# A change to a kernel

A Trainium2 kernel in raw Bass. Each change is traced through the code before it is run; then its result is given, and at the end why.

## The inputs

From the reference program:

~~~python
D_MODEL = 2048
BATCH = 1
SEQ = 256
DEPTH = 1
POOL_WIDTH = 1024
POOL_GROUPS = 4
POOL_WINDOWS = (2, 4, 8, 16)
POOL_GROUP_DIM = POOL_WIDTH // POOL_GROUPS
CONF_WIDTH = 1024
CONF_KERNEL = 31
SCONV_WIDTH = 1024
SCONV_KERNEL = 3
N_BRANCH = 3
OFF_POOL = POOL_WIDTH
OFF_CONF = OFF_POOL + 2 * CONF_WIDTH
OFF_SCONV = OFF_CONF + 3 * SCONV_WIDTH
D_IN = OFF_SCONV + N_BRANCH * D_MODEL
D_FF = 5504
FFN_KERNEL = 3
EPS = 1e-6
DEPTH_2 = 2
GRID_W = 64
CTX_LEN = 256
HD = 64
H_A = 8
D_A = H_A * HD
H_B = 12
HKV_B = 4
D_B = H_B * HD
KV_B = HKV_B * HD
H_C = 6
NOPE_C = 128
ROPE_DIM = 64
QK_C = NOPE_C + ROPE_DIM
V_C = 128
D_C = H_C * V_C
Q_LORA = 768
KV_LORA = 512
D_MIX = D_A + D_B + D_C
N_IN = 3 * D_A + D_B + 2 * KV_B + Q_LORA + KV_LORA + ROPE_DIM + D_MIX
NA_ROWS = 8
NA_COLS = 16
SW_WINDOW = 128
SW_BLOCK = 128
Q_BLOCK = 128
ROPE_BASE = 10000.0
ADA_SCALE = 0.5
NEG_INF = -1e30
_drawn_inputs = setup_inputs
def setup_inputs(seed=0):
    out = dict(first_inputs(seed))
    for name, value in second_inputs(seed + 1).items():
        if name != "x":
            out[name + "_2"] = value
    return out
def setup_inputs(seed=0):
    import zlib
    import numpy as np
    out = dict(_drawn_inputs(seed))
    spreads = {}
    factors = {'gate_b': 8.0,
     'pool_scale': 2.673,
     'conf_conv_b': 4.894,
     'conf_ln_g': 3.374,
     'conf_ln_b': 8.0,
     'ctx_2': 3.242,
     'norm_w_2': 8.0,
     'b_ada_2': 8.0,
     'qn_a_2': 8.0,
     'kn_a_2': 8.0,
     'rpb_a_2': 8.0,
     'qn_b_2': 8.0,
     'kn_b_2': 8.0,
     'sink_b_2': 8.0,
     'qa_norm_2': 8.0,
     'kva_norm_2': 8.0,
     'w_qb_2': 4.386,
     'qn_c_2': 8.0,
     'kn_c_2': 8.0}
    for name, (base, spread) in spreads.items():
        noise = np.random.default_rng([zlib.crc32(name.encode()), seed]).standard_normal(out[name].shape)
        drawn = base * np.exp(spread * noise) if base else spread * noise
        out[name] = __import__('jax').numpy.asarray(drawn.astype(out[name].dtype))
    for name, factor in factors.items():
        out[name] = (out[name] * factor).astype(out[name].dtype)
    return out
~~~

## The kernel

This version passes the check below. Parts that the changes do not touch are left out, as marked.

~~~python
from contextlib import ExitStack
import numpy as np
import concourse.bass as bass
from concourse import mybir
F32 = mybir.dt.float32
F32R = mybir.dt.float32r
ALU = mybir.AluOpType
ACT = mybir.ActivationFunctionType
AX_X = mybir.AxisListType.X
P = 128
D = 2048
S = 256
KD = D // P
# ... lines 14 to 17 left out
BANKS = 4
S_BANK, T_BANK, O_BANK = 2, 4, 6
BIASES = 2
# ... lines 21 to 37 left out
LAYERS = 2
HD = 64
H_A, H_B, HKV_B, H_C = 8, 12, 4, 6
# ... lines 41 to 43 left out
SW_WINDOW = 128
# ... lines 45 to 47 left out
NEG = -1e30
B_ORDER = [3 * (2 * t + a) + i for t in range(2) for i in range(3) for a in range(2)]
# ... lines 50 to 53 left out
def weave(quarters, mods, before=0, lags=(0, 1, 2)):
# ... lines 55 to 102 left out
OUT_ROWS = [(j, 2 - n, half_) for some in zip(_shift, _gate) for n, j in enumerate(some) for half_ in range(2)]
# ... lines 104 to 113 left out
for _l in range(LAYERS):
    _n = Z_SPLIT[_l]
    PHASES += [(f"z{_l}", 2 * _n[0] + Z_MODS[_l], _n[0]), (f"a{_l}", 24 + row_mods(f"a{_l}"), 12), (f"za{_l}", 2 * _n[1] + row_mods(f"za{_l}"), _n[1]),
               (f"b{_l}", 20, 10), (f"zb{_l}", 2 * _n[2] + row_mods(f"zb{_l}"), _n[2]), (f"c{_l}", 22 + (2 * len(C1_ROWS) if _l else row_mods("c0")), 11), (f"kvb{_l}", 12, 12),
# ... lines 118 to 122 left out
    _q, _t = _q + _nq, _t + _nt
NQ = _q
def _banks():
    banks, free, last = [], [], {}
# ... lines 127 to 133 stand in the diff
            free.append(BANKS + last[b] + 1 if b in last else 1)
            last[b] = ts
    return banks, free
BANK, FREE = _banks()
CHUNKS = {}
for _l in range(LAYERS):
    CHUNKS.update({Q0[f"kvb{_l}"] + _i: KV_LORA // P for _i in range(12)})
    CHUNKS.update({Q0[f"qb{_l}"] + _i: Q_LORA // P for _i in range(9)})
CHUNKS.update({Q0["ffn_rest"] + 4 * FF_REST + _i: FF_REST for _i in range(16)})
def _converted():
    of = []
    for name, nq, _ in PHASES:
# ... lines 146 to 151 left out
        elif name in ROW_WEAVE or name in ("c1", "out0"):
# ... lines 153 to 157 left out
C0 = {name: next(c for c, s in enumerate(SQ) if s >= Q0[name]) for name, _, _ in PHASES}
# ... lines 159 to 184 left out
STAGES.insert(STAGES.index("out0"), "gains1")
STAGE = {name: n + 1 for n, name in enumerate(STAGES)}
# ... lines 187 to 199 left out
def build(nc, stream, xT, ctxT, params, consts, natten, out):
    c_dram = nc.dram_tensor("c_dram", (2, P * KD), F32, kind="Internal").ap()
    resid = nc.dram_tensor("resid_dram", (P, KD * 2 * S), F32, kind="Internal").ap()
    KIB = 1024
    at = {}
    top = [(nc.sbuf_base + 31) // 32 * 32]
    def region(name, size):
        at[name] = top[0]
        top[0] += (size + 31) // 32 * 32
        assert top[0] <= nc.sbuf_usable_end, (name, top[0], nc.sbuf_usable_end)
    def sb(name, shape, dt, where, off=0):
        return nc.alloc_sbuf_tensor_at(name, [P] + list(shape), dt, offset=at[where] + off)
    region("raw", SLOTS * QW * 4)
    region("whi", HI_SLOTS * QW * 4)
    region("x", KD * 2 * S * 4)
# ... lines 215 to 221 stand in the diff
    region("crow", 2 * QW * 4 - KD * 32 * 4 - PO["final_g"] * 4 // 32 * 32)
    region("params", NPARAM * 4)
    region("halves_r", P * 4)
    raw = sb("raw", [SLOTS, QW], F32, "raw")
    wlo = sb("wlo", [SLOTS, QW], F32R, "raw")
    whi = sb("whi", [HI_SLOTS, QW], F32R, "whi")
    X = sb("X", [KD, 2 * S], F32, "x")
# ... lines 229 to 232 left out
    qkv = sb("qkv", [12, 2 * S], F32, "q")
    vtok = sb("vtok", [4, 6 * P], F32, "q", 24 * KIB)
    ckvcat = sb("ckvcat", [KV_LORA // P, 4 * S], F32R, "q", 22 * KIB)
    cqk = sb("cqk", [18, 2 * S], F32, "hcat")
    cq_rst = sb("cq_rst", [2 * S], F32, "hcat", 36 * KIB)
    par = sb("par", [NPARAM], F32, "params")
    con = sb("con", [CO["invcount"]], F32, "consts")
    invcount = sb("invcount", [NCONST - CO["invcount"]], F32, "q", 36 * KIB)
    o = 0
    ada_t = sb("ada_t", [2, 96], F32, "small", o); o += 96 * 2 * 4
# ... lines 243 to 249 stand in the diff
    col_stat = sb("col_stat", [6, 8], F32, "small", o); o += 48 * 4
    row_sum = sb("row_sum", [2, 4], F32, "small", o); o += 8 * 4
    kpe_sum = sb("kpe_sum", [8], F32, "small", o)[:, 0:4]; o += 8 * 4
    qk_weight = sb("qk_weight", [8], F32, "small", o)[:, 0:1]; o += 8 * 4
    q_factor = sb("q_factor", [H_C, 4], F32, "small", o); o += 24 * 4
    q_minus = sb("q_minus", [H_C, 4], F32, "small", o); o += 24 * 4
# ... lines 256 to 282 left out
    probs = sb("probs", [2, 2, 2 * S], F32, "work", 0)
    probsT = sb("probsT", [2, 4 * P], F32, "work", 8 * KIB)
    bias = sb("bias", [BIASES, 2, S], F32, "q", 16 * KIB)
    csq = sb("csq", [4, 2 * S], F32, "q", 12 * KIB)
    def pv(name, i, n=1):
        if isinstance(i, int):
            return par[:, PO[name] + i:PO[name] + i + n]
        return par[:, bass.ds(i + PO[name], n)]
# ... lines 291 to 293 left out
    with ExitStack() as ctx:
        psum = ctx.enter_context(nc.psum_tensor("psum", [P, 8, 512], F32))
# ... lines 296 to 358 left out
        s_ready = sem("s_ready")
        max_ready = sem("max_ready")
# ... lines 361 to 363 left out
        pt_ready = sem("pt_ready")
# ... lines 365 to 376 left out
        ycat_lo = sem("ycat_lo")
# ... lines 378 to 398 left out
        def job(name, srcs, n, width, scale=(), cat=(), after=None, roped=False, eps=EPS, at_=None, pairs=None):
            nonlocal src_no, cat_no, pair_no
            jobs.append(dict(name=name, srcs=srcs, n=n, width=width, scale=scale, cat=cat, after=after,
                             roped=roped, no=len(jobs), src0=src_no, cat0=cat_no, eps=eps, at=at_, pairs=pairs,
# ... lines 403 to 405 left out
            pair_no += KD // 2 if pairs else 0
# ... lines 407 to 420 left out
            return cq_rst[p0:p1, 0:w] if jobs[j]["name"] == "cq" else rst[p0:p1, j % 2, 0:w]
        def sum_of(j):
            if jobs[j]["at"]:
                c = jobs[j]["at"][0]
                return psum[:, 7, c:c + S]
# ... lines 426 to 432 stand in the diff
        group("ln", lambda: job("ln", [whole(ln_sum[:, 1, :])], BR, S, at_=(0, rst[:, 1, 0:S])))
        group("norm2", lambda: running("norm2", racc[:, 0, 0:S], 0, rst[:, 0, 0:S]))
        group("hc0", lambda: running("hc0", racc[:, 0, S:2 * S], S, rst[:, 0, S:2 * S], (0, 1)))
        group("hx0", lambda: running("hx0", racc[:, 1, 0:S], 0, rst[:, 1, 0:S], (0, 0), EPS * EPS))
# ... lines 437 to 439 left out
        QROPE, KN, KR = 6, 9, 15
        def layer_jobs(l):
# ... lines 442 to 444 left out
            def heads(base, count, pname, width, roped):
                for k in range(count):
                    ap = qkv[:, base + k, 0:width]
                    job(pname, [(ap, halves, 0, P)], HD, width, scale=[(ap, pv(pname, l), 0, P)], roped=roped)
# ... lines 449 to 456 left out
            def lora(name, base, count, pname, cat, first):
                w = chunks_w(l) if name == "cq" else 2 * S
                srcs = [whole(qkv[:, base + k, 0:w]) for k in range(count)]
                pieces = [(qkv[:, base + k, 0:w], [(0, w, pv(pname, count * l + k), None)], cat, first + k)
# ... lines 461 to 478 left out
        def projections(name, l):
# ... lines 480 to 493 left out
            if name in "ab":
                nt = 12 if name == "a" else 10
# ... lines 496 to 502 left out
            else:
# ... lines 504 to 509 left out
                k0, v0, q0_ = 11, 17, 23
# ... lines 511 to 544 left out
            for u in items:
                items[u].sort(key=lambda it: order.index(it[0]))
# ... lines 547 to 550 left out
        for l in range(LAYERS):
            w_ = chunks_w(l)
            csqs.append(dict(l=l, src=qkv[:, 10, :], sel=halves[:, 0:1], col=24, width=2 * S, group=0, tile=4, psum=False))
            for h in range(H_C):
                csqs.append(dict(l=l, src=cqk[:, KN + h, :], sel=ones[:, 0:1], col=4 * (h % 2), width=2 * S, group=h // 2,
                                 tile=11 + h, psum=False))
            for i in range(9):
                t, m = i // 3, i % 3
                if m == 0:
                    csqs.append(dict(l=l, src=psum[:, BANK[T0[f"qb{l}"] + i], 0:w_], sel=halves[:, 0::HD],
                                     col=40, width=w_, group=3 + t, tile=23 + i, psum=True))
                else:
                    csqs.append(dict(l=l, src=cqk[:, 2 * t + m - 1, 0:w_], sel=ones[:, 0:1], col=32 + 4 * (m - 1), width=w_,
# ... lines 564 to 569 left out
        tiles_of_c = [projections("c", l)[0] for l in range(LAYERS)]
        def copied(first, t):
            return first + t + 1 + BANKS
        pairs, PAIRS_OF = [], {}
        biases = []
        def pair_of(l, kind, c, qt):
# ... lines 576 to 612 stand in the diff
            assert len(at) == n + 2 and max(at) < slots
            z0 = sum(Z_SPLIT[l][:"ab".index(kind) + 1])
            for s, p in at.items():
                assert p < 2 or pairs[PAIRS_OF[f"{kind}{l}"][p - 2]]["c"] + (0 if kind == "a" else 4) < z0 + (s - 2) // 4
            return at
        PIECE = {"pooled": 0, "sconv": 8, "acc": 16, "ffn": 32}
        XT = {"wo": 0, "ffn": KD, "out0": 2 * KD, "out1": 3 * KD + 1}
        RS = {"ln": 0, "wo": KB, "ctx": KB + KD, "ffn": KB + 2 * KD, "out0": KB + 3 * KD}
        SIG = {"conf": 0, "sconv": 8, "br_c": 16, "br_a": 32, "br_b": 48, "ffn": 64, "z0": 64 + FF_CH, "z1": 64 + FF_CH + KD}
        Z_TILE = [[(name, t) for name, n in zip((f"z{l}", f"za{l}", f"zb{l}"), Z_SPLIT[l]) for t in range(n)]
                  for l in range(LAYERS)]
# ... lines 624 to 629 left out
        def _(sp):
            def x_piece(i):
                n = KD // X_PIECES
                sp.dma_start(X[:, n * i:n * i + n, 0:S], xT[:, n * i:n * i + n, :]).then_inc(x_in[i], 16)
# ... lines 634 to 674 left out
            for a, b in done:
                sp.wait_ge(x_tile, XT["out1"] + b)
                sp.dma_start(out[:, a:b, :], X[:, a:b, 0:S]).then_inc(out_done, 16)
            sp.wait_ge(out_done, 16 * len(done))
        @block.scalar
        def _(act):
            def hi(c, d=0):
# ... lines 682 to 688 left out
                act.activation(whi[:, c % HI_SLOTS, 0:n], raw[:, slot, 0:n], ACT.Copy).then_inc(hi_ready, 1)
# ... lines 690 to 694 left out
            def squares(j, a, b):
                J = jobs[j]
                if J["name"] in SPLIT:
# ... lines 698 to 701 left out
                    act.activation(sq_hi[:, i + 1, 0:J["width"]], sq[:, i, 0:J["width"]], ACT.Copy).then_inc(sq_split, 1)
# ... lines 703 to 732 left out
            def piece(n, nb, cat, k, c0):
                act.wait_ge(piece_ready, n + nb + 1)
                act.activation(pick(cat, k, c0, c0 + S), tmp[:, n % 2, 0:S], ACT.Copy).then_inc(piece_hi, 1)
            def of_tile(func, dst, bank, s, d, no, nb, bias=0.0, width=S, scale=1.0, c0=0, done=sig_ready):
                act.wait_ge(weights_used, s + d + SLOTS + 1)
                act.wait_ge(sig_used, no + nb + 1)
                act.activation(dst[:, no % 2, 0:width], psum[:, bank, c0:c0 + width], func, bias=bias,
                               scale=scale).then_inc(done, 1)
# ... lines 741 to 744 left out
            def pair(j, m):
# ... lines 746 to 749 left out
                for i in range(2):
                    k = 2 * m + i
                    act.activation(hfull[:, n % 2, i, :], scaled[:, n % 2, i, :], ACT.Identity,
                                   scale=gain[:, k, c:c + 1], bias=ada_t[:, c, 48 * l + k:48 * l + k + 1])
                act.drain()
                act.activation(hcat[:, 2 * m:2 * m + 2, S * c:S * c + S], hfull[:, n % 2, :, :],
                               ACT.Copy).then_inc(h_hi, 1)
# ... lines 757 to 759 left out
            for i in range(X_PIECES):
                n = KD // X_PIECES
                act.wait_ge(x_in[i], 16)
                for k in range(n * i, n * i + n):
                    act.activation(hcat[:, k, S:2 * S], X[:, k, 0:S], ACT.Identity,
                                   scale=pv("norm1_g", k)).then_inc(xg_hi, 1)
# ... lines 766 to 775 left out
            act.activation(halves_r[:, :], halves, ACT.Copy).then_inc(halves_in, 1)
            def conf(i):
                for k in range(8):
                    if not (isinstance(i, int) and k + AHEAD < FRONT):
                        hi(C0["conf"] + k + AHEAD, 8 * i)
                    if k % 2 == 1:
                        act.wait_ge(h1_tmp, 4 * i + (k // 2 + 1))
                        act.activation(pick(hcat, 4 * i + k // 2, 0, S), tmp[:, k // 2 % 2, 0:S],
                                       ACT.Copy).then_inc(h1_hi, 1)
# ... lines 785 to 792 left out
            for k in range(16):
                hi(C0["pool"] + k + AHEAD)
                if k % 2 == 1:
# ... lines 796 to 799 left out
                    act.activation(pool_input(t)[:, PADW:], psum[:, (T0["pool"] + t) % BANKS, 0:S],
                                   ACT.Copy).then_inc(pool_copied, 1)
# ... lines 802 to 817 left out
            for k in range(2):
                hi(C0["mix"] + k + AHEAD)
                act.wait_ge(weights_used, Q0["mix"] + k + SLOTS + 1)
                for m in range(4):
                    t = 4 * k + m
                    act.activation(hcat[:, KB + t, S:2 * S], psum[:, BANK[T0["mix"] + t], 0:S], ACT.Identity,
                                   scale=pv("pool_scale", t)).then_inc(mixed_hi, 1)
            def branch(name, r):
                def body(i):
                    for k in range(24):
                        s, d = Q0[name] + k, 24 * i
                        hi(C0[name] + k + AHEAD, d)
                        if k % 3 == 1:
                            t = k // 3
                            of_tile(ACT.Identity, right, (T0[name] + 2 * t) % BANKS, s, d, SIG[name] + t, 8 * i,
                                    bias=pv("gate_b", 8 * i + (KD * r + t)), c0=S, done=right_ready)
# ... lines 834 to 848 left out
            def ln_at(t):
# ... lines 850 to 857 left out
                elif t in (10, 11):
                    for k in four:
                        act.wait_ge(ln_ready, k + 1)
                        act.activation(glu[:, k, :], conv[:, k, :], ACT.Sigmoid, bias=pv("ln_b", k)).then_inc(ln_act, 1)
                elif t in (12, 13):
                    for k in four:
                        act.wait_ge(ln_ready, KB + k + 1)
                        act.activation(thirdcat[:, k, 0:S], conv[:, k, :], ACT.Copy).then_inc(ln_act, 1)
# ... lines 866 to 868 left out
            def y_hi(l, g):
# ... lines 870 to 874 left out
                act.activation(hcat[:, at:at + b - a, 0:chunks_w(l)], X[:, a:b, 0:chunks_w(l)], ACT.Copy).then_inc(ycat_hi, 1)
# ... lines 876 to 880 left out
            def wo(i):
                for k in range(8):
                    hi(C0["wo"] + k + AHEAD, 8 * i)
                    if k % 2 == 1:
# ... lines 885 to 887 left out
                        act.activation(pick(hcat, 4 * i + t, 0, S), pick(X, 4 * i + t, 0, S), ACT.Identity,
                                       scale=pv("norm2_g", 4 * i + t)).then_inc(norm2_hi, 1)
                        square(RS["wo"] + t, t % 2, d, [lambda: pick(X, 4 * i + t, 0, S)], [1.0])
            repeat(act, 4, wo)
            def ffn(weave_, c0, cb, n, g=0, at_=None, wide=None):
                for t, e in enumerate(weave_):
                    if wide is not None and 0 < t <= 2 * n:
                        ts = T0["ffn"] + 32 * wide + t - 1
                        act.wait_ge(weights_used, SQ[c0 + weave_[t - 1]["cpos"] + 1] + SLOTS + 1)
                        act.wait_ge(psum_free, BANKS + ts - 1)
                        act.activation(tmp[:, (t - 1) % 2, S:2 * S], psum[:, BANK[ts], S:2 * S], ACT.Copy).then_inc(up_right, 1)
# ... lines 899 to 936 left out
            def norm_extra(t):
                k = t - 2
                if 0 <= k < KD:
                    act.wait_ge(h2_tmp, k + 1)
                    act.activation(hcat[:, k, S:2 * S], h2_stage(k), ACT.Copy).then_inc(h2_hi, 1)
# ... lines 942 to 958 left out
            def for_heads(todo, first, l):
                for it in sorted(todo, key=lambda it: it[0] not in ("sq", "csq")):
# ... lines 961 to 976 left out
                    elif it[0] == "vt":
                        n = it[1]
                        act.wait_ge(vt_ready, n + 1)
                        act.activation(vtok[:, :, vts[n][1]:vts[n][1] + P],
                                       psum[:, 7, :].rearrange("p (t c) -> p t c", t=4),
                                       ACT.Copy).then_inc(vt_used, 1)
                    elif it[0] == "cat" and it[2] < len(jobs[it[1]]["cat"]):
                        cat_hi_part(jobs[it[1]], it[2])
                    elif it[0] == "sq":
                        act.wait_ge(psum_free, copied(first, it[4]))
# ... lines 987 to 1013 stand in the diff
                        width=chunks_w(l), scale=0.5)
            def z_beside(kind, l, carry):
                name, us = f"z{kind}{l}", PAIRS_OF[f"{kind}{l}"]
                at = beside(kind, l)
                z0 = sum(Z_SPLIT[l][:"ab".index(kind) + 1])
                n = Z_SPLIT[l]["ab".index(kind) + 1]
# ... lines 1020 to 1032 left out
            for l in range(LAYERS):
# ... lines 1034 to 1039 left out
                for m in range(KD // 2):
                    pair(JOBS_OF[f"hx{l}"][0], m)
                    if l and m == 1:
                        act.wait_ge(x_tile, XT["out0"] + KD + 1)
                        act.wait_ge(rsq_used, RS["out0"] + KD + 1)
# ... lines 1045 to 1073 left out
                for t, e in enumerate(OUT_WEAVE):
                    for k in range(2 if t < KD - 1 else 1):
                        hi(C0["out0"] + 2 * t + k + AHEAD)
                    act.wait_ge(x_tile, XT["out0"] + t + 1)
                    act.wait_ge(rsq_used, RS["out0"] + t + 1)
# ... lines 1079 to 1083 left out
        def _(vec):
# ... lines 1085 to 1088 left out
            def lo(c, d=0, dc=None):
# ... lines 1090 to 1093 left out
                vec.wait_ge(hi_ready, c + (d if dc is None else dc) + 1)
# ... lines 1095 to 1173 left out
            vec.sem_inc(psum_free, BANKS)
# ... lines 1175 to 1192 left out
            def conf(i):
                for k in range(8):
                    s, d = Q0["conf"] + k, 8 * i
                    ps = psum[:, (T0["conf"] + k // 2) % BANKS, 0:S]
# ... lines 1197 to 1206 left out
                    elif k % 4 == 1:
                        tile_done(s, d)
                        vec.tensor_tensor(half[:, 1, :], ps, rst_of(norm1), ALU.mult).then_inc(psum_free, 1)
                    else:
                        tile_done(s, d)
                        vec.tensor_tensor(half[:, 0, :], ps, rst_of(norm1), ALU.mult).then_inc(psum_free, 1)
# ... lines 1213 to 1442 left out
            vec.tensor_scalar(sinks[:, :], pv("sink", 0, LAYERS * H_B), -1.0, None, ALU.mult)
# ... lines 1444 to 1543 left out
            def gate0_products(name, e, out):
                for pos, a in e["mods"]:
# ... lines 1546 to 1549 left out
                    for c in range(2):
                        start = gate0_half[:, c, t:t + 1] if half_ else pv("b_ada", j)
                        total = ada_t[:, c, j:j + 1] if half_ else gate0_half[:, c, t:t + 1]
# ... lines 1553 to 1556 left out
            def gate1_products(e):
                for pos, a in e["mods"]:
# ... lines 1559 to 1563 left out
                    total = ada_t[:, 0, j:j + 1] if half_ else gate_half[:, 0, t:t + 1]
                    fence()
                    vec.tensor_tensor_reduce(psum[:, 6:8, :].rearrange("p b c -> p (b c)"), raw[:, s % SLOTS, :],
                                             crow1[:, QW * half_:QW * half_ + QW], 1.0, start, ALU.mult, ALU.add,
                                             total).then_inc(gate1_mods, 1)
# ... lines 1569 to 1573 left out
            def projected(name, l):
                tiles_, items = projections(name, l)
                for u, (s, nq) in enumerate(t[0:2] for t in tiles_):
# ... lines 1577 to 1592 left out
                    ps = psum[:, BANK[T0[f"{name}{l}"] + u], 0:w]
                    if name == "c" and u >= 23 and (u - 23) % 3 == 0:
                        vec.wait_ge(csq_ready, CSQS * l + 7 + u - 23 + 1)
                        vec.tensor_scalar(dst[:, j, 0:w], ps, pv("qn_cr", l), None, ALU.mult).then_inc(psum_free, 1)
                    else:
                        vec.tensor_copy(dst[:, j, 0:w], ps).then_inc(psum_free, 1)
# ... lines 1599 to 1601 left out
            def for_heads(todo, l):
                lows = [it[1] for it in todo if it[0] == "sqlo"]
                fins = [it for it in todo if it[0] == "fin"]
                for it in todo:
# ... lines 1606 to 1609 left out
                    elif it[0] == "kpe":
                        vec.tensor_tensor(qk_weight, pv("kn_cn", l), pv("qn_cn", l), ALU.mult)
                        vec.tensor_scalar(cqk[:, KR, :], qkv[:, 10, :], pv("kn_cr", l), None, ALU.mult)
                    elif it[0] == "rope":
# ... lines 1614 to 1629 left out
                        if r in ROPES_OF[f"kpe{l}"]:
                            for c in (1, 2):
                                vec.tensor_copy(cqk[:, KR + c, :], cqk[:, KR, :])
                            fence()
                    elif it[0] == "cat":
                        cat_chunk(it[1], it[2])
                    elif it[0] in ("kfin", "qfin"):
                        mean_squares(l, it[1] + (3 if it[0] == "qfin" else 0))
                    elif it[0] == "spread":
# ... lines 1639 to 1647 stand in the diff
                    vec.wait_ge(bias_in[n % BIASES], 16 * (n // BIASES + 1))
                    vec.scalar_tensor_tensor(ps[:, :, 0:S], bias[:, n % BIASES, :, :], 1.0 / u["scale"], ps[:, :, 0:S],
                                             ALU.mult, ALU.add)
                    fence()
                elif u["swa"] is not None:
                    a = P * (1 - u["swa"])
# ... lines 1654 to 1689 stand in the diff
                no, w = SIG[f"z{l}"] + z, chunks_w(l)
                vec.wait_ge(sig_ready, no + 1)
                vec.scalar_tensor_tensor(X[:, z, 0:w], tmp[:, no % 2, 0:w], 1.0, psum[:, BANK[T0[name] + t], 0:w], ALU.add,
                                         ALU.mult).then_inc(psum_free, 1)
                vec.drain().then_inc(sig_used, 1)
            def z_beside(kind, l, carry):
                name, us = f"z{kind}{l}", PAIRS_OF[f"{kind}{l}"]
                at = beside(kind, l)
                z0 = sum(Z_SPLIT[l][:"ab".index(kind) + 1])
                n = Z_SPLIT[l]["ab".index(kind) + 1]
                pending = None
                for s in range(4 * n):
# ... lines 1702 to 1704 left out
                    if p is not None and p < len(us):
# ... lines 1706 to 1708 left out
                    if pending and (s % 2 or p is not None or s + 1 not in at):
# ... lines 1710 to 1715 left out
                    if p is not None and p >= 2:
                        gated(us[p - 2])
                    if p is not None and p < len(us):
# ... lines 1719 to 1724 left out
            for l in range(LAYERS):
# ... lines 1726 to 1730 left out
                    tile_done(Q0["out0"] + OUT_WEAVE[-1]["pos"] + 1, 0)
# ... lines 1732 to 1794 left out
                def row_products(e):
                    for pos, a in e["mods"]:
                        s, (j, n, half_) = Q0["out0"] + pos, OUT_ROWS[a]
                        vec.wait_ge(raw_in[s % SLOTS], 16 * (s // SLOTS + 1))
                        for c in range(n):
                            part = gate_half[:, c, a // 2:a // 2 + 1]
                            start = part if half_ else pv("b_ada", j)
                            total = ada_t[:, c, j:j + 1] if half_ else part
# ... lines 1803 to 1827 left out
                        out_tile(0, t, BANK[T0["out0"] + t], s, 0)
                        vec.drain().then_inc(x_tile, 1)
        @block.tensor
        def _(pe):
            def weight(c, col, n=P):
                return whi[:, c % HI_SLOTS, col:col + n], wlo[:, SQ[c] % SLOTS, col:col + n]
            def tile(s, d, ts, td, cat, c0, loff, width, nq=2, nch=8, k0=0, ready=None, beside_=None, rows=(), rows_made=None, made=0):
                pe.wait_ge(psum_free, FREE[ts] + td)
# ... lines 1836 to 1853 left out
            def wide_tile(s, d, ts, td, c0, k0=0, ready=None):
                pe.wait_ge(psum_free, FREE[ts] + td)
# ... lines 1856 to 1862 left out
            def wide_chunk(s, bank, c0, k, kk, first, last):
                h, l_ = weight(s, P * k)
                both = hcat[:, kk, :].rearrange("p (l t c) -> p t l c", l=2, t=2)[:, c0 // S, :, :]
# ... lines 1866 to 1997 left out
            def branch(name, cat, c0, loff, k0):
                def body(i):
                    for t in range(8):
                        s, ts = C0[name] + 24 * i + 3 * t, T0[name] + 16 * i + 2 * t
# ... lines 2002 to 2025 left out
            def down_tile(s, d, ts, td, nch):
                pe.wait_ge(psum_free, FREE[ts] + td)
# ... lines 2028 to 2031 left out
            def late(q0, d, t0, td, nch, ready, halved):
                for first in (True, False):
                    if not first:
                        ready()
                    for t in range(LATE):
                        if first:
                            pe.wait_ge(psum_free, t0 + t + td + 1)
                        for kk in range(nch - 1) if first else (nch - 1,):
                            if first and kk == 0:
                                pe.wait_ge(lo_ready, q0 + t + d + 1)
# ... lines 2042 to 2083 left out
            def projected(name, l):
                tiles_, items = projections(name, l)
                first = T0[f"{name}{l}"]
                for u, (s, nq, nch, cat, k0, w) in enumerate(t[0:6] for t in tiles_):
                    if u == 1 and PAIRS_OF[f"{name}{l}"][0]:
                        pe.wait_ge(o_used, PAIRS_OF[f"{name}{l}"][0])
# ... lines 2090 to 2103 left out
            def for_heads(todo, first, l):
                for it in todo:
# ... lines 2106 to 2120 left out
                    elif it[0] == "spread":
# ... lines 2122 to 2127 left out
                        for h in range(2):
                            for b in range(4):
                                rk = col_stat[:, g, 4 * h + b:4 * h + b + 1].to_broadcast([P, P])
# ... lines 2131 to 2138 left out
                            pe.wait_ge(vt_used, n)
                        for c in range(4):
                            last = pe.transpose(psum[:, 7, P * c:P * c + P], vts[n][0][:, P * c:P * c + P], cv("ident"))
                        last.then_inc(vt_ready, 1)
            def scores(no):
# ... lines 2144 to 2161 stand in the diff
            def values(no):
                u = pairs[no]
# ... lines 2164 to 2175 stand in the diff
                    scores(us[p])
                if p >= 2:
                    values(us[p - 2])
                if 1 <= p <= len(us):
                    transposes(us[p - 1])
            def z_beside(kind, l, carry):
                name, us = f"z{kind}{l}", PAIRS_OF[f"{kind}{l}"]
# ... lines 2183 to 2193 left out
                for t in range(Z_SPLIT[l]["ab".index(kind) + 1]):
# ... lines 2195 to 2197 left out
            def token_sums(j):
# ... lines 2199 to 2201 left out
                pe.wait_ge(rsq_ready, RS["out0"] + KD)
# ... lines 2203 to 2212 left out
            def last_out0(c, quarters=(0, 1), between=None):
                s, bank = C0["out0"] + OUT_WEAVE[-1]["cpos"], 5 if c else BANK[T0["out0"] + KD - 1]
                if not c:
                    pe.wait_ge(psum_free, FREE[T0["out0"] + KD - 1])
# ... lines 2217 to 2230 left out
            def out_chunks(l, t, a, b, rows=()):
                s, ts, w = C0[f"out{l}"] + 2 * t, T0[f"out{l}"] + t, chunks_w(l)
                dst = psum[:, BANK[ts], 0:w]
                if a == 0:
                    pe.wait_ge(psum_free, FREE[ts])
# ... lines 2236 to 2254 left out
            for l in range(LAYERS):
# ... lines 2256 to 2281 left out
                pe.wait_ge(psum_free, BANKS + 1 + max(t for t in q_tiles if BANK[t] in (S_BANK, S_BANK + 1)))
# ... lines 2283 to 2308 left out
                        tile(C0["out0"] + e["cpos"], 0, T0["out0"] + t, 0, hcat, 0, 2 * S, w, k0=Y_PLACE,
                             rows=e["mods"], rows_made=gate_mods)
# ... lines 2311 to 2313 left out
        def _(pool):
# ... lines 2315 to 2369 left out
            pool.dma_start(X[:, :, S:2 * S], ctxT).then_inc(ctx_in, 16)
# ... lines 2371 to 2410 left out
            def biases_in(name):
                for n in PAIRS_OF[name]:
                    b = pairs[n]["bias"]
                    if b is not None:
                        if b >= BIASES:
                            prev = next(u for u in pairs if u["bias"] == b - BIASES)
                            pool.wait_ge(max_ready, prev["no"] + 1)
                        l, c, qt = biases[b]
                        pool.dma_start(bias[:, b % BIASES, :, :], natten[l, c, qt]).then_inc(bias_in[b % BIASES], 16)
# ... lines 2420 to 2431 left out
            for l in range(LAYERS):
                r = resid.rearrange("p (k t) -> p k t", k=KD)[:, :, 0:S]
                pool.wait_ge(vector_stage, STAGE["out0" if l else "x_ffn"])
                pool.dma_start(r, X[:, :, 0:S]).then_inc(spilled, 16)
# ... lines 2436 to 2438 left out
                else:
                    pool.dma_start(crow1[:, :], c_dram[0].unsqueeze(0).to_broadcast([P, P * KD])).then_inc(crow1_in, 16)
# ... lines 2441 to 2444 left out
                if l == 0:
# ... lines 2446 to 2448 left out
                    pool.dma_start(crow_ctx[:, :], c_dram[1].unsqueeze(0).to_broadcast([P, P * KD])).then_inc(crow_in, 16)
                    pool.wait_ge(vt_used, VTS_OF["c0"][-1] + 1)
                    pool.dma_start(crow[:, :], c_dram[0].unsqueeze(0).to_broadcast([P, P * KD])).then_inc(crow_in, 16)
                for a, b, done in ((0, 8, 4), (8, KD, len(YCAT))):
                    pool.wait_ge(ycat_lo, len(YCAT) * l + done)
                    pool.dma_start(X[:, a:b, 0:S], r[:, a:b, :]).then_inc(resid_in[a // 8], 16)
                    if l == 0:
                        pool.dma_start(X[:, a:b, S:2 * S], ctxT[:, a:b, :]).then_inc(resid_in[a // 8], 16)
# ... lines 2457 to 2559 left out
def _consts():
# ... lines 2561 to 2571 left out
    swa = np.where(np.abs(i[:, None] - i[None]) <= SW_WINDOW, 0.0, NEG)
    assert not swa[:P, :P].any() and not swa[P:, P:].any()
    swa = np.concatenate([swa[:P, P:], swa[P:, :P]], axis=1)
# ... lines 2575 to 2609 left out
~~~

## The check

Each version is built for the chip and then run in the instruction-level simulator with its race detector on. The run must end, and the outputs must be finite and agree with the reference within bounds. A version can fail by a data race, a semaphore race, a deadlock, NaN or inf, wrong values, a read of memory that it has not written, or a refusal by the build. The simulator fills memory that was never written with NaN and refuses most reads of bytes that still belong to an earlier tile. The race detector takes semaphore waits and drains, with what follows from them, as order. Queue order serves between TensorE's matmuls and transposes, except in the row-tile case below; on another engine it does not order a compute instruction's write after an earlier compute instruction's read, whatever the distance. It also counts as data races, when nothing orders them, two engines on one PSUM bank and 32-partition quadrant, reads included; two matmuls from different row tiles of one tiling mode into one bank and quadrant; and two Pool instructions in which different Q7 cores both read or both write the same 16 partitions, the cores being counted from each operand's start partition. A wait on an engine's compute instruction covers its earlier compute instructions. Most reads of SBUF or PSUM bytes last written under another tensor's name are refused, padding included.

## Change 1, to the kernel above

~~~diff
--- before.py
+++ after.py
@@ -127,7 +127,7 @@
     for name, _, nt in PHASES:
         for t in range(nt):
             ts = len(banks)
-            b = ts % 2 if name[:2] in ("za", "zb") else (ts + 2 * (name == "out0")) % BANKS
+            b = ts % 2 if name[:2] in ("za", "zb") else ts % BANKS
             if name == "mix" and t >= BANKS:
                 b += BANKS
             banks.append(b)
@@ -215,7 +215,7 @@
     region("hcat", KD * 4 * S * 4)
     region("q", 38 * KIB)
     region("consts", CO["invcount"] * 4)
-    region("small", (96 * 2 + KD * 3 + 24 + LAYERS * H_B + S + 120) * 4)
+    region("small", (96 * 2 + KD * 3 + 24 + LAYERS * H_B + S + 144) * 4)
     region("work", 16 * KIB)
     region("gate_mod", 4 * KD * 4)
     region("cs", KD * 32 * 4)
@@ -243,7 +243,7 @@
     gain = sb("gain", [KD, 2], F32, "small", o); o += KD * 2 * 4
     cs = sb("cs", [KD, 32], F32, "cs", 0)
     csig = sb("csig", [KD, 2], F32, "q", 6 * KIB)
-    stat = sb("stat", [24], F32, "small", o); o += 24 * 4
+    stat = sb("stat", [48], F32, "small", o); o += 48 * 4
     sinks = sb("sinks", [LAYERS * H_B], F32, "small", o); o += LAYERS * H_B * 4
     fin_gain = sb("fin_gain", [KD], F32, "small", o); o += KD * 4
     fin_rst = sb("fin_rst", [S], F32, "small", o); o += S * 4
@@ -426,7 +426,7 @@
             return psum[:, 4 + j % 2, 0:jobs[j]["width"]]
         def by_token(j):
             return jobs[j]["name"] == "hx1"
-        hx1_factor = stat[:, 20:22]
+        hx1_factor = stat[:, 40:42]
         def running(name, acc, c, dst, pairs=None, eps=EPS):
             job(name, [whole(acc)], D, S, eps=eps, at_=(c, dst), pairs=pairs)
         group("norm1", lambda: job("norm1", [whole(X[:, k, 0:S]) for k in range(KD)], D, S))
@@ -576,37 +576,47 @@
             q0 = P * qt
             ctx_q = qt >= 2
             k0, nk = (S, S) if ctx_q else (0, 2 * S)
-            u = dict(no=len(pairs), kind=kind, c=c, nk=nk, k0=k0, q0=q0, bias=None, swa=None, sink=None,
+            nt = 2 * S // nk
+            u = dict(no=len(pairs), kind=kind, c=c, nk=nk, nt=nt, k0=k0, q0=q0, bias=None, swa=None, sink=None,
                      scale=(QK_C if kind == "c" else HD) ** -0.5)
             halves_ = [slice(HD * a, HD * a + HD) for a in range(2)]
+            def queries(ap):
+                return [ap[:, q0 + P * t:q0 + P * t + P] for t in range(nt)]
             if kind == "a":
-                u.update(qk=[[(qkv[r, c, q0:q0 + P], qkv[r, 4 + c, k0:k0 + nk]) for r in halves_]], v=[P * c, P * c + HD],
-                         nv=HD, y=X[:, c, q0:q0 + P])
+                u.update(qk=[[(queries(qkv[r, c, :]), qkv[r, 4 + c, k0:k0 + nk]) for r in halves_]], v=[P * c, P * c + HD],
+                         nv=HD, y=X[:, c, q0:q0 + P * nt])
                 if not ctx_q:
                     u["bias"] = len(biases)
                     biases.append((l, c, qt))
             elif kind == "b":
                 t = c // 3
-                u.update(qk=[[(qkv[r, c, q0:q0 + P], qkv[r, 6 + t, k0:k0 + nk]) for r in halves_]], v=[P * t, P * t + HD],
-                         nv=HD, y=X[:, 4 + c, q0:q0 + P], sink=H_B * l + B_ORDER[2 * c])
+                u.update(qk=[[(queries(qkv[r, c, :]), qkv[r, 6 + t, k0:k0 + nk]) for r in halves_]], v=[P * t, P * t + HD],
+                         nv=HD, y=X[:, 4 + c, q0:q0 + P * nt], sink=H_B * l + B_ORDER[2 * c])
                 assert B_ORDER[2 * c + 1] == B_ORDER[2 * c] + 3
                 if not ctx_q:
                     u["swa"] = qt
             else:
-                u.update(qk=[[(cqk[:, 2 * c + a, q0:q0 + P], cqk[:, KN + 2 * c + a, k0:k0 + nk]) for a in range(2)],
-                             [(cqk[r, QROPE + c, q0:q0 + P], cqk[r, KR + c, k0:k0 + nk]) for r in halves_]],
-                         v=[P * (2 * c), P * (2 * c + 1)], nv=P, y=X[:, 10 + 2 * c:12 + 2 * c, q0:q0 + P])
+                u.update(qk=[[(queries(cqk[:, 2 * c + a, :]), cqk[:, KN + 2 * c + a, k0:k0 + nk]) for a in range(2)],
+                             [(queries(cqk[r, QROPE + c, :]), cqk[r, KR + c, k0:k0 + nk]) for r in halves_]],
+                         v=[P * (2 * c), P * (2 * c + 1)], nv=P, y=X[:, 10 + 2 * c:12 + 2 * c, q0:q0 + P * nt])
             pairs.append(u)
         for l in range(LAYERS):
             for kind, n in (("a", H_A // 2), ("b", H_B // 2), ("c", H_C // 2)):
                 start = len(pairs)
                 for c in range(n):
-                    for qt in (0, 2, 1, 3) if l == 0 else (0, 1):
+                    for qt in (0, 2, 1) if l == 0 else (0, 1):
                         pair_of(l, kind, c, qt)
                 PAIRS_OF[f"{kind}{l}"] = range(start, len(pairs))
+        def column(name, no):
+            n = 2 * pairs[no]["nt"]
+            a = 8 * ("max", "minus", "total", "factor", "sink").index(name) + 4 * (no % 2)
+            return stat[:, a:a + n]
+        def by_tile(ap, no):
+            return ap.rearrange("p (h t) -> p h t", h=2)
         def s_bank(no):
             u = pairs[no]
-            return S_BANK if u["kind"] != "c" or no % 2 == 0 else 0
+            first = next(us[0] for us in PAIRS_OF.values() if no in us)
+            return S_BANK if u["kind"] != "c" or (no - first) % 2 == 0 else 0
         def beside(kind, l):
             n, slots = len(PAIRS_OF[f"{kind}{l}"]), 4 * Z_SPLIT[l]["ab".index(kind) + 1]
             at = {2 + -(-p * (slots - 3) // (n + 1)): p for p in range(n + 2)}
@@ -987,27 +997,28 @@
                         squares(it[1], it[2], it[3])
             def probabilities(no):
                 u = pairs[no]
-                b, nk = 2 * (no % 2), u["nk"]
+                nk, nt, qt = u["nk"], u["nt"], u["q0"] // P
+                minus, total, sink = column("minus", no), column("total", no), column("sink", no)
                 act.wait_ge(max_ready, no + 1)
                 if no >= 2:
                     act.wait_ge(t_ready, no - 1)
                 for h in range(2):
-                    negmax = stat[:, 4 + b + h:5 + b + h]
-                    if u["sink"] is not None:
-                        act.activation(stat[:, 16 + b + h:17 + b + h], pv("sink", u["sink"] + 3 * h), ACT.Exp, bias=negmax)
-                    scale = u["scale"]
-                    if u["kind"] == "c":
-                        i, qt = 2 * u["c"] + h, u["q0"] // P
-                        scale = q_factor[:, i, qt:qt + 1]
-                    last = act.activation(probs[:, no % 2, h, 0:nk], psum[:, s_bank(no) + h, 0:nk], ACT.Exp, bias=negmax,
-                                          scale=scale, accum_out=stat[:, 8 + b + h:9 + b + h])
+                    for t in range(nt):
+                        i = nt * h + t
+                        if u["sink"] is not None:
+                            act.activation(sink[:, i:i + 1], pv("sink", u["sink"] + 3 * h), ACT.Exp, bias=minus[:, i:i + 1])
+                        scale = u["scale"]
+                        if u["kind"] == "c":
+                            scale = q_factor[:, 2 * u["c"] + h, qt + t:qt + t + 1]
+                        last = act.activation(probs[:, no % 2, h, nk * t:nk * t + nk],
+                                              psum[:, s_bank(no) + h, nk * t:nk * t + nk], ACT.Exp, bias=minus[:, i:i + 1],
+                                              scale=scale, accum_out=total[:, i:i + 1])
                 last.then_inc(exp_ready, 1)
             def transposed(no):
-                nk = pairs[no]["nk"]
                 act.wait_ge(t_ready, no + 1)
                 if no:
                     act.wait_ge(o_ready, no)
-                act.activation(probsT[:, :, 0:nk], psum[:, T_BANK:T_BANK + 2, 0:nk], ACT.Copy).then_inc(pt_ready, 1)
+                act.activation(probsT[:, :, :], psum[:, T_BANK:T_BANK + 2, :], ACT.Copy).then_inc(pt_ready, 1)
             def gate(l, z):
                 name, t = Z_TILE[l][z]
                 of_tile(ACT.Tanh, tmp, BANK[T0[name] + t], SQ[C0[name] + 2 * t + 1], 0, SIG[f"z{l}"] + z, 0,
@@ -1639,9 +1650,9 @@
                         scale_k(l, it[1])
             def maxima(no):
                 u = pairs[no]
-                b, nk = 2 * (no % 2), u["nk"]
+                nt, qt = u["nt"], u["q0"] // P
                 ps = psum[:, s_bank(no):s_bank(no) + 2, :]
-                top_, negmax = stat[:, b:b + 2], stat[:, 4 + b:6 + b]
+                top_, negmax = column("max", no), column("minus", no)
                 vec.wait_ge(s_ready, no + 1)
                 if u["bias"] is not None:
                     n = u["bias"]
@@ -1654,36 +1665,38 @@
                     mask = cv("swa", P * u["swa"], P * u["swa"] + P).unsqueeze(1).to_broadcast([P, 2, P])
                     vec.tensor_tensor(ps[:, :, a:a + P], ps[:, :, a:a + P], mask, ALU.add)
                     fence()
-                vec.reduce_max(top_, ps[:, :, 0:nk], AX_X)
+                vec.reduce_max(top_, ps.rearrange("p h (t k) -> p (h t) k", t=nt), AX_X)
                 fence()
+                top_, negmax = by_tile(top_, no), by_tile(negmax, no)
                 if u["kind"] == "c":
-                    qt = u["q0"] // P
-                    vec.tensor_tensor(negmax, top_, q_minus[:, 2 * u["c"]:2 * u["c"] + 2, qt], ALU.mult).then_inc(max_ready, 1)
+                    vec.tensor_tensor(negmax, top_, q_minus[:, 2 * u["c"]:2 * u["c"] + 2, qt:qt + nt],
+                                      ALU.mult).then_inc(max_ready, 1)
                 elif u["sink"] is None:
                     vec.tensor_scalar(negmax, top_, -u["scale"], None, ALU.mult).then_inc(max_ready, 1)
                 else:
-                    vec.scalar_tensor_tensor(negmax, top_, -u["scale"], sinks[:, u["sink"]:u["sink"] + 4:3], ALU.mult,
-                                             ALU.min).then_inc(max_ready, 1)
+                    sink = sinks[:, u["sink"]:u["sink"] + 4:3].unsqueeze(2).to_broadcast([P, 2, nt])
+                    vec.scalar_tensor_tensor(negmax, top_, -u["scale"], sink, ALU.mult, ALU.min).then_inc(max_ready, 1)
             def norms(no):
                 u = pairs[no]
-                b = 2 * (no % 2)
-                total, rsum = stat[:, 8 + b:10 + b], stat[:, 12 + b:14 + b]
+                nk, nt = u["nk"], u["nt"]
+                total, rsum = column("total", no), column("factor", no)
                 vec.wait_ge(exp_ready, no + 1)
                 if u["sink"] is not None:
-                    vec.tensor_tensor(total, total, stat[:, 16 + b:18 + b], ALU.add)
+                    vec.tensor_tensor(total, total, column("sink", no), ALU.add)
                     fence()
                 vec.reciprocal(rsum, total)
                 fence()
-                for h in range(2):
-                    pr = probs[:, no % 2, h, 0:u["nk"]]
-                    last = vec.tensor_scalar(pr, pr, rsum[:, h:h + 1], 0.5, ALU.mult, ALU.mult)
+                for i in range(2 * nt):
+                    pr = probs[:, no % 2, i // nt, nk * (i % nt):nk * (i % nt) + nk]
+                    last = vec.tensor_scalar(pr, pr, rsum[:, i:i + 1], 0.5, ALU.mult, ALU.mult)
                 last.then_inc(probs_ready, 1)
             def gated(no):
                 u = pairs[no]
                 vec.wait_ge(o_ready, no + 1)
-                o_ = psum[:, O_BANK, 0:P]
+                n = P * u["nt"]
+                o_ = psum[:, O_BANK, 0:n]
                 if u["kind"] == "c":
-                    o_ = psum[:, O_BANK, 0:2 * P].rearrange("p (h q) -> p h q", h=2)
+                    o_ = psum[:, O_BANK, 0:2 * n].rearrange("p (h q) -> p h q", h=2)
                 vec.tensor_tensor(u["y"], o_, u["y"], ALU.mult).then_inc(o_used, 1)
             def z_done(l, z):
                 name, t = Z_TILE[l][z]
@@ -2144,18 +2157,19 @@
                 u = pairs[no]
                 if no:
                     pe.wait_ge(exp_ready, no if u["kind"] != "c" else max(no - 1, 1))
+                nk = u["nk"]
                 for m, both in enumerate(u["qk"]):
-                    for h, (q, k) in enumerate(both):
-                        last = pe.matmul(psum[:, s_bank(no) + h, 0:u["nk"]], q, k, start=(m == 0),
-                                         stop=(m == len(u["qk"]) - 1))
+                    for t in range(u["nt"]):
+                        for h, (q, k) in enumerate(both):
+                            last = pe.matmul(psum[:, s_bank(no) + h, nk * t:nk * t + nk], q[t], k, start=(m == t == 0),
+                                             stop=(m == len(u["qk"]) - 1 and t == u["nt"] - 1))
                 last.then_inc(s_ready, 1)
             def transposes(no):
-                u = pairs[no]
                 pe.wait_ge(probs_ready, no + 1)
                 if no:
                     pe.wait_ge(pt_ready, no)
                 for h in range(2):
-                    for c in range(u["nk"] // P):
+                    for c in range(2 * S // P):
                         last = pe.transpose(psum[:, T_BANK + h, P * c:P * c + P], probs[:, no % 2, h, P * c:P * c + P],
                                             cv("ident"))
                 last.then_inc(t_ready, 1)
@@ -2164,12 +2178,13 @@
                 pe.wait_ge(pt_ready, no + 1)
                 if no:
                     pe.wait_ge(o_used, no)
-                n, nv = u["nk"] // P, u["nv"]
-                for c, h in [(c, h) for c in range(n) for h in range(2)] if nv == HD else \
-                        [(c, h) for h in range(2) for c in range(n)]:
+                n, nt, nv = u["nk"] // P, u["nt"], u["nv"]
+                for t, c, h in [(t, c, h) for t in range(nt) for c in range(n) for h in range(2)] if nv == HD else \
+                        [(t, c, h) for t in range(nt) for h in range(2) for c in range(n)]:
                     v = vtok[:, u["k0"] // P + c, u["v"][h]:u["v"][h] + nv]
-                    dst = psum[nv * h:nv * h + nv, O_BANK, 0:P] if nv == HD else psum[:, O_BANK, P * h:P * h + P]
-                    last = pe.matmul(dst, v, probsT[:, h, P * c:P * c + P], start=(c == 0), stop=(c == n - 1))
+                    dst = psum[nv * h:nv * h + nv, O_BANK, P * t:P * t + P] if nv == HD else \
+                        psum[:, O_BANK, P * (nt * h + t):P * (nt * h + t) + P]
+                    last = pe.matmul(dst, v, probsT[:, h, P * (n * t + c):P * (n * t + c) + P], start=(c == 0), stop=(c == n - 1))
                 last.then_inc(o_ready, 1)
             def attend(p, us):
                 if p < len(us):
~~~

### Trace

1. The diff in order.
- `_banks`: the two-bank shift of `out0` goes, so BANK and FREE change for `out0` and whatever follows it.
- `small` grows from 120 to 144 words in its last term, and `stat` from 24 to 48 columns. `hx1_factor` moves to 40:42.
- `pair_of`: adds `nt`, query lists and wider `y`. Layer 0 drops qt=3.
- `column`, `by_tile` and a relative `s_bank` are new.
- `probabilities`, `maxima`, `norms`, `gated`, `scores` and `values` gain the tile count `nt`, and `transposed` and `transposes` lose `nk`.

2. Space. The words visible in the region are 96*2+48+24+24+256+144 = 688, so 2752 bytes, against 2656 before. Both are multiples of 32, so the region grows 96 bytes, exactly the growth of `stat`. The full total needs SLOTS and HI_SLOTS, which are left out, so it is not formed.

3. Do the columns of `stat` collide? `8 * index + 4 * (no % 2)` gives max 0-7, minus 8-15, total 16-23, factor 24-31 and sink 32-39. Each has width 2*nt, at most 4. `hx1_factor` sits at 40:42. No overlap arises among the printed users.

4. Pair numbering. Layer 0: a is 4*3=12 (0-11), b is 18 (12-29), c is 9 (30-38). Layer 1: a 39-46, b 47-58, c 59-64. The last start is odd, so an absolute parity would open c1 in banks 0,1. The new `(no - first) % 2` opens both c phases in banks 2,3 as before.
The last c0 pair, 38, has relative index 8 and uses 2,3. Formerly it was 51, odd, and used 0,1.

5. Does that flip harm `out0`? The bank shift of two is removed in the same change, so the first `out0` tiles keep the same relation to the last score pair: early tiles land in the other two banks if they did so before. `out1` was never shifted, and c1 still ends at relative index 5, banks 0,1. FREE is derived from the same list (`BANKS + last[b] + 1`), so the psum_free waits follow the new banks. The early `out0` issue lines are left out and T0 cannot be formed, but both sides move by two banks.

6. Scores of a context pair, a0 no=1: nk=256, nt=2, q0=256. `queries` gives columns 256:384 and 384:512. The order is t0h0 to bank 2 columns 0:256, t0h1 to bank 3, t1h0 to bank 2 columns 256:512, t1h1 to bank 3. `start=(m == t == 0)` is true only at t=0. Is t=1 then added to old data? The Trainium skill (PSUM) says that the first matmul clears the bits of the whole 2 KiB bank over its quadrants, and that a later one without the flag overwrites where the bit is clear. Columns 256:512 have clear bits, so t=1 overwrites.
For c, m=0 runs t=0,1; m=1 then adds to both with bits set. A second start there would have wiped bits, and none is issued.
Row tiles: head 0 stays on one bank, head 1 on the next, so two row tiles never share a bank in the half-row matmuls.

7. Score bank reuse. For a and b, `exp_ready, no` covers pair no-1. For c, `max(no - 1, 1)` covers no-2, which is the pair with the same bank by relative parity. At no=30 it covers only up to 28, while 29 used bank 2. `projected("c")` waits `o_used, PAIRS_OF[...][0]` = 30 earlier on TensorE, which means that pair 29 was gated, hence exponentiated. At 59 the same wait gives 59. That order holds.

8. Maxima. `ps` is [P,2,512]; `"p h (t k) -> p (h t) k"` with nt=2 has strides 512=2*256, so it merges into four rows, index nt*h+t, matching `column`. Exactly the columns written by scores are read. `by_tile` makes [P,2,2]; `q_minus[:, 2c:2c+2, 2:4]` has the same shape. The sinks become [P,2] broadcast to [P,2,nt]. Only `ps` is in PSUM, so no Vector instruction has two PSUM inputs here, and the `bias` and `swa` steps run only for latent queries with nk=512.

9. Probabilities: i=nt*h+t, scale `q_factor[:, 2c+h, 2+t]`, output columns 256t. Every [P,1] slice lies in width 4. Are `stat` columns rewritten early? Scalar writes total and sink of pair no after `t_ready, no - 1`, so transposes(no-2) are done, which needed probs_ready of no-2, after Vector read total, sink and factor. Vector writes minus of no after norms(no-2) waited for exp_ready; the placement of `norms` inside the step is left out, though the pipeline of PE shows one pair per step.

10. Norms: i runs 0-3; i//nt is the head, i%nt the tile, and `probs` columns 256*(i%nt) fit. Transposes now always cover four chunks per head, 2*S//P=4. All 512 columns of `probs` were written in either form, so `transposed` copies no unwritten PSUM in banks 4,5.

11. Values: for ctx n=2, chunk n*t+c runs 0..3 and v is vtok 2+c. For a and b, t=0 finishes both c before t=1 starts; its start clears bits but keeps the finished data in columns 0:128. Heads sit in different quadrants. For c, columns P*(2h+t) reach 512, one bank exactly, and each group closes before the next opens. `gated` reads 256 columns, or 512 viewed as [2,256], against `X[:, 10+2c:12+2c, 256:512]`. Shapes agree; `o_used` guards the next pair.

12. Do builder asserts in `beside` survive? The maximum key is 2+(slots-3)=slots-1. Distinctness gets easier with fewer pairs. For the z assert, chunk c's first gate comes at fraction (3c+2)/13 for a0 against (4c+2)/17 before: c=0 .154 against .118, c=3 .846 against .824. For b0, (3c+2)/19 against (4c+2)/25: c=5 .895 against .88. All are later, so the gate tile is still done first.

13. Biases: prefetch waits `prev["no"] + 1` from the list, and numbering of biases follows qt<2 only. In a0 the order 0,2,1 gives biases at no=0,2,3,5; bias 2 waits max_ready 1. No cycle appears. The conversion of finished y chunks (`y_hi`, `ycat_lo`) is partly left out; a count of four pairs per chunk there could not be seen.

14. Weighing. No fault was found in the printed lines. The riskiest new access is the unflagged score matmul at columns 256:512, closed by `start=(m == t == 0)` clearing the whole bank. Residual risk lies in unprinted waits around `out0` and the y conversion. A pass is the forecast.

Verdict before the run: it passes the check (chance of passing: 83 in 100).

### Result

The version passed the check. It also gave the right result on a Trainium2 chip.

## Why change 1 passed

A near version failed with a data race:

~~~text
PsumBankConflict: PSUM bank conflict (core 0): PE WRITE(psum) and the earlier DVE READ(psum) both use PSUM bank 2, partitions 0-31, and nothing orders them: the earlier instruction is DVE instruction #2469 and engine PE is only synchronized with DVE instructions through #2468.
Prior Instruction I-11571 : DVE TensorReduce wait:S[s_ready]>=39 out=[dt.float32@stat_69_set:[[48, 128], [1, 2]]] in=[dt.float32@psum_set+1024:[[4096, 128], [512, 2], [1, 512]]] op=AluOpType.max axis=AxisListType.X 
[cut]
~~~

From that version to this one:

~~~diff
--- before.py
+++ after.py
@@ -128,5 +128,5 @@
         for t in range(nt):
             ts = len(banks)
-            b = ts % 2 if name[:2] in ("za", "zb") else (ts + 2 * (name == "out0")) % BANKS
+            b = ts % 2 if name[:2] in ("za", "zb") else ts % BANKS
             if name == "mix" and t >= BANKS:
                 b += BANKS
@@ -616,5 +616,6 @@
         def s_bank(no):
             u = pairs[no]
-            return S_BANK if u["kind"] != "c" or no % 2 == 0 else 0
+            first = next(us[0] for us in PAIRS_OF.values() if no in us)
+            return S_BANK if u["kind"] != "c" or (no - first) % 2 == 0 else 0
         def beside(kind, l):
             n, slots = len(PAIRS_OF[f"{kind}{l}"]), 4 * Z_SPLIT[l]["ab".index(kind) + 1]
~~~

The risk lies after the last score pair of layer 0. Dropping qt=3 leaves 9 c0 pairs instead of 12, so the phase ends on pair 38, relative index 8, in banks 2,3. Before the change it ended on pair 51, in banks 0,1, and the shift `2 * (name == "out0")` moved `out0` by two banks.

The near version keeps that shift. Its message shows the reduce that waits `s_ready>=39`, which is `maxima(38)`, reading at offset 1024, bank 2. A TensorE write to that bank is ordered only through the DVE instruction before it. The writer is not named; of the two lines in which the near version differs from the passing one, only the shift of `out0` acts before layer 1, which points to an early `out0` tile. `psum_free` counts tile evacuations and does not cover that read.

With `ts % BANKS`, `out0` moves by two banks. The banks that its first tiles then meet last held pair 37, and TensorE waits for `exp_ready` of pair 37 before it issues them; those exponentials waited `max_ready` of `maxima(37)`.

The other differing line, `(no - first) % 2`, leaves 30 to 38 unchanged because 30 is even. It matters for c1, which starts at 59: c1 still opens in banks 2,3, where the q-tile wait on `S_BANK` expects it, and ends in 0,1 with `out1` unshifted. Keeping only absolute parity was not run.

The deciding rule is the message's: two engines on one bank and quadrant need an order. The PSUM page of the Trainium skill says the same.

The trace in hindsight. The forecast was right. One detail of step 1 is false and did not bear on the outcome: `BANK` does not change for the phases after `out0`, whose banks do not depend on the removed shift; there only `FREE` of the first few tiles changes. Steps 4 and 5 decided it: pair 38 in banks 2,3 where 51 had used 0,1, the shift removed along with it, and c1 kept on its old banks by relative parity. The near message confirms the bank of pair 38. Step 5 rested on unprinted issue lines and an unformed T0 ("if they did so before"), step 9 on the unprinted place of `norms`, step 13 on the unprinted parts of `y_hi` and `ycat_lo`. The result settles those doubts for this build. Step 14 named another access, the unflagged score matmul, as the riskiest.

To carry over. When a change alters how many items a ping-pong phase issues, recompute which PSUM banks its last item holds, and check them against the banks of the next phase's first tiles and the wait that orders those writes after the last reads. Recheck the opening bank of each later phase whose start index changes parity.
